# A change to a kernel

A Trainium2 kernel in Tile for eight cores. Each change is traced through the code before it is run; then its result is given, and at the end why.

## The inputs

From the reference program:

~~~python
D_MODEL = 1024
BATCH = 1
SEQ = 512
DEPTH = 2
N_MIXERS = 2
N_GLA_LAYERS = (DEPTH + 1) // 2
N_ATTN_LAYERS = DEPTH // 2
GRID_W = 64
GLA_HEADS = 4
GLA_KEY_DIM = D_MODEL // 2
GLA_VAL_DIM = D_MODEL
GLA_DK = GLA_KEY_DIM // GLA_HEADS
GLA_DV = GLA_VAL_DIM // GLA_HEADS
GLA_GATE_RANK = 16
GLA_GATE_NORMALIZER = 16.0
GLA_CHUNK = 64
GLA_IN_DIM = 2 * GLA_KEY_DIM + 2 * GLA_VAL_DIM + 2 * GLA_GATE_RANK
ATTN_HEAD_DIM = 128
ATTN_Q_HEADS = D_MODEL // ATTN_HEAD_DIM
ATTN_KV_HEADS = 2
ATTN_GROUP = ATTN_Q_HEADS // ATTN_KV_HEADS
ATTN_QKV_DIM = (ATTN_Q_HEADS + 2 * ATTN_KV_HEADS) * ATTN_HEAD_DIM
QUERY_BLOCK = 128
ROPE_THETA = 10000.0
ROPE_PAIRS_PER_AXIS = ATTN_HEAD_DIM // 4
D_FF = 2816
CONV_WIDTH = 3
NORM_EPS = 1e-6
kernel_name = 'hybrid_gla_gqa2drope_convffn_encoder'
_drawn_inputs = setup_float32
def setup_float32(seed: int = 0) -> dict:
    key = jax.random.key(0)
    ks = jax.random.split(key, 20)
    nrm = lambda k, shape, s: jax.random.normal(k, shape, jnp.float32) * s
    NG, NA = N_GLA_LAYERS, N_ATTN_LAYERS
    return {
        'x': nrm(ks[0], (BATCH, SEQ, D_MODEL), 1.0),
        'norm_mix': 1.0 + nrm(ks[1], (DEPTH, D_MODEL), 0.01),
        'norm_ffn': 1.0 + nrm(ks[2], (DEPTH, D_MODEL), 0.01),
        'gla_w_in': nrm(ks[3], (NG, D_MODEL, GLA_IN_DIM), D_MODEL ** -0.5),
        'gla_w_gate_up_f': nrm(ks[4], (NG, GLA_GATE_RANK, GLA_KEY_DIM), GLA_GATE_RANK ** -0.5),
        'gla_b_gate_f': nrm(ks[5], (NG, GLA_KEY_DIM), 0.1),
        'gla_w_gate_up_b': nrm(ks[6], (NG, GLA_GATE_RANK, GLA_KEY_DIM), GLA_GATE_RANK ** -0.5),
        'gla_b_gate_b': nrm(ks[7], (NG, GLA_KEY_DIM), 0.1),
        'gla_norm': 1.0 + nrm(ks[8], (NG, GLA_DV), 0.01),
        'gla_w_out': nrm(ks[9], (NG, GLA_VAL_DIM, D_MODEL), GLA_VAL_DIM ** -0.5),
        'attn_w_qkv': nrm(ks[10], (NA, D_MODEL, ATTN_QKV_DIM), D_MODEL ** -0.5),
        'attn_q_norm': 1.0 + nrm(ks[11], (NA, ATTN_HEAD_DIM), 0.01),
        'attn_k_norm': 1.0 + nrm(ks[12], (NA, ATTN_HEAD_DIM), 0.01),
        'attn_w_out': nrm(ks[13], (NA, ATTN_Q_HEADS * ATTN_HEAD_DIM, D_MODEL),
                          (ATTN_Q_HEADS * ATTN_HEAD_DIM) ** -0.5),
        'ffn_w_up': nrm(ks[14], (DEPTH, D_MODEL, 2 * D_FF), D_MODEL ** -0.5),
        'ffn_w_conv': nrm(ks[15], (DEPTH, CONV_WIDTH, 2 * D_FF), CONV_WIDTH ** -0.5),
        'ffn_b_conv': nrm(ks[16], (DEPTH, 2 * D_FF), 0.01),
        'ffn_w_down': nrm(ks[17], (DEPTH, D_FF, D_MODEL), D_FF ** -0.5),
    }
def setup_float32(seed=0):
    import zlib
    import numpy as np
    out = dict(_drawn_inputs(seed))
    spreads = {}
    factors = {'norm_mix': 4.313,
     'norm_ffn': 5.795,
     'gla_b_gate_f': 2.853,
     'gla_b_gate_b': 2.903,
     'gla_norm': 8.0,
     'attn_q_norm': 38.552,
     'attn_k_norm': 45.035,
     'ffn_b_conv': 16.48}
    for name, (base, spread) in spreads.items():
        noise = np.random.default_rng([zlib.crc32(name.encode()), seed]).standard_normal(out[name].shape)
        drawn = base * np.exp(spread * noise) if base else spread * noise
        out[name] = __import__('jax').numpy.asarray(drawn.astype(out[name].dtype))
    for name, factor in factors.items():
        out[name] = (out[name] * factor).astype(out[name].dtype)
    return out
def setup_inputs():
    return {k: jnp.asarray(v).astype(jnp.bfloat16) for k, v in setup_float32(0).items()}
~~~

## The kernel

This version passes the check below. Parts that the changes do not touch are left out, as marked.

~~~python
import numpy as np
import ml_dtypes
import concourse.bass as bass
from concourse import mybir
F32 = mybir.dt.float32
F16 = mybir.dt.float16
BF = mybir.dt.bfloat16
U8 = mybir.dt.uint8
AF = mybir.ActivationFunctionType
ALU = mybir.AluOpType
MESH = ("core_a", "core_b", "hbm")
S, D, NQ = 512, 1024, 4
HT = 256
EPS = 1e-6
ASC = 1.0 / 16.0
def input_shard_spec():
    head = ("core_a", "core_b")
    return {
        "ffn_w_down": (None, MESH, None),
        "gla_w_gate_up_f": (None, None, head),
        "gla_w_gate_up_b": (None, None, head),
        "gla_b_gate_f": (None, head),
        "gla_b_gate_b": (None, head),
        "gla_norm": (None, "hbm"),
    }
def _consts():
    p = np.arange(128)
    rot = np.zeros((128, 128), np.float32)
    for d in range(64):
        rot[d + 64, d] = -1.0
        rot[d, d + 64] = 1.0
    le = (p[:, None] <= p[None, :]).astype(np.float32)
    ge = (p[:, None] >= p[None, :]).astype(np.float32)
    mf = (p <= 63).astype(np.float32)[:, None]
    mb = (p >= 64).astype(np.float32)[:, None]
    tri = np.concatenate([le - mf, ge - mb, mf - le, mb - ge, mf, mb, -mf, -mb], 1).astype(np.float16)
    t = np.arange(S)
    inv = 10000.0 ** (-np.arange(32, dtype=np.float64) / 32)
    ang = np.concatenate([(t // 64)[:, None] * inv, (t % 64)[:, None] * inv], 1).T
    ang = np.concatenate([ang, ang], 0)
    cs = np.concatenate([np.cos(ang), np.sin(ang)], 1).astype(np.float32)
    return tri, rot.astype(np.float16), cs, (1.0 - le).astype(np.uint8)
def kernel(tc, ins, outs):
    nc = tc.nc
    out = outs[0]
    V, A, G, PE, SP = nc.vector, nc.scalar, nc.gpsimd, nc.tensor, nc.sync
    tri_n, rot_n, cs_n, cm_n = _consts()
    tri_d = nc.inline_tensor(tri_n, name="c_tri")
    rot_d = nc.inline_tensor(rot_n, name="c_rot")
    cs_d = nc.inline_tensor(cs_n, name="c_cs")
    cm_d = nc.inline_tensor(cm_n, name="c_cm")
    pid = SP.partition_id()
    GR = [list(range(8))]
    from contextlib import ExitStack
    with ExitStack() as st:
        cp = st.enter_context(tc.sbuf_pool(name="cp", bufs=1))
        ps = st.enter_context(tc.psum_pool(name="ps", bufs=8))
        POOLQ = {}
        def T(shape, dt, name):
            return cp.tile(shape, dt, name=name)
        def Q(shape, dt, name):
            return POOLQ["q"].tile(shape, dt, name=name)
        def W(shape, dt, tag, bufs=2):
            return POOLQ["q"].tile(shape, dt, name=tag, tag=tag, bufs=bufs)
        def P(shape=(128, 512), dt=F32):
            return ps.tile(list(shape), dt, name="pp", tag="pp")
        gst = ExitStack()
        POOLQ["q"] = gst.enter_context(tc.sbuf_pool(name="gp", bufs=1))
        w_in = ins["gla_w_in"][0].rearrange("(c p) n -> p c n", p=128)
        wr = Q([128, 8, 32], BF, "wr")
        stg = T([32, 128], BF, "stg")
        A.dma_start(out=stg[0:16, :], in_=ins["norm_mix"].rearrange("a (c p) -> (a c) p", p=128))
        A.dma_start(out=wr[:], in_=w_in[:, :, 3072:3104])
        A.preload_act_table_set("natural_log_exp_and_others")
        xo = T([64, D], BF, "xo")
        SP.dma_start(out=xo[:], in_=ins["x"][0].rearrange("(h n) d -> h n d", h=2)[:, bass.ds(pid * 32, 32), :])
        zz = T([128, 512], BF, "zz")
        V.memset(zz[:], 0.0)
# ... lines 79 to 81 left out
        V.memset(wup_g[:], 0.0)
        rT = T([33, S], F16, "rT")
        V.memset(rT[32:33, :], 1.0)
        wq = Q([128, 8, 128], BF, "wq")
        wk_ = Q([128, 8, 128], BF, "wk_")
        SP.dma_start(out=wq[:], in_=w_in[:, :, bass.ds(hd * 128, 128)])
        SP.dma_start(out=wk_[:], in_=w_in[:, :, bass.ds(hd * 128 + 512, 128)])
        SP.dma_start(out=wup_g[0:16, 0, :], in_=ins["gla_w_gate_up_f"][0])
        SP.dma_start(out=wup_g[16:32, 1, :], in_=ins["gla_w_gate_up_b"][0])
        SP.dma_start(out=wup_g[32:33, 0, :], in_=ins["gla_b_gate_f"][:, :])
        SP.dma_start(out=wup_g[32:33, 1, :], in_=ins["gla_b_gate_b"][:, :])
        SP.dma_start(out=stg2[0:1, :], in_=ins["gla_norm"][:, :])
        identf = T([128, 128], F32, "identf")
        G.memset(identf[:], 1.0)
        G.affine_select(out=identf[:], in_=identf[:], pattern=[[-1, 128]], compare_op=ALU.is_equal, fill=0.0, base=0, channel_multiplier=1)
        cbf = T([128, 128], BF, "cbf")
        G.tensor_copy(cbf[:], identf[:])
        identh = T([128, 128], F16, "identh")
        onesb = T([128, 128], BF, "onesb")
        G.memset(onesb[:], 1.0)
# ... lines 102 to 105 left out
        G.dma_start(out=stg2[1:2, :], in_=ins["attn_q_norm"][:, :])
        G.dma_start(out=stg2[2:3, :], in_=ins["attn_k_norm"][:, :])
        G.dma_start(out=stg[16:32, :], in_=ins["norm_ffn"].rearrange("a (c p) -> (a c) p", p=128))
        G.tensor_copy(identh[:], identf[:])
        lsc = T([128, 1], F32, "lsc")
        G.memset(lsc[:], -0.5 * float(np.log(128.0)))
        def gate(dst, src):
            G.tensor_copy(dst, src)
        wv = Q([128, 8, 128], BF, "wv")
        wg = Q([128, 8, 128], BF, "wg")
        tri = Q([128, 516], F16, "tri")
        cm = Q([128, 128], U8, "cm")
        wo1 = cp.tile([128, 8, D], BF, name="wo1", tag="wo")
        wu, wd, cvt = [None, None], [None, None], [None, None]
        def load_ffn(i, src_gate=None):
            wu[i] = T([128, 8, 2, 352], BF, f"wu{i}")
            if src_gate is not None:
                gate(wu[i][0:1, 0, 1, 0:1], src_gate)
            src = ins["ffn_w_up"][i].rearrange("(c p) n -> p c n", p=128)
            for q in range(2):
                for a in (1, 0):
                    SP.dma_start(out=wu[i][:, 4 * q:4 * q + 4, a, :], in_=src[:, 4 * q:4 * q + 4, bass.ds(pid * 352 + a * 2816, 352)])
        def load_wd(i, src_gate=None):
            wd[i] = T([128, 3, D], BF, f"wd{i}")
            if src_gate is not None:
                gate(wd[i][0:1, 0, 0:1], src_gate)
            for q in range(2):
                SP.dma_start(out=wd[i][:, q, :], in_=ins["ffn_w_down"][i, 128 * q:128 * q + 128, :])
            SP.dma_start(out=wd[i][0:96, 2, :], in_=ins["ffn_w_down"][i, 256:352, :])
        kvh = pid // 4
        wqkv = T([128, 8, 384], BF, "wqkv")
        wq_src = ins["attn_w_qkv"][0].rearrange("(c p) n -> p c n", p=128)
        rotm = T([128, 128], F16, "rotm")
        ro = T([128, 8, 2, 32], BF, "ro")
        rog = T([128, 8, 2, 32], F32, "rog")
        hq = [T([128, 2, S], F16, f"hq{q}") for q in range(NQ)]
        h3 = [T([128, 2, S], F16, f"h3{q}") for q in range(NQ)]
        hall = [None] + [[T([128, 4, S], F16, f"hall{i}{q}") for q in range(2)] for i in (1, 2)]
        NR = [2, 4]
        rec = [[[T([128, 8, 8 // NR[h], 32], F16, f"rec{i}{h}{q}") for q in range(NR[h])] for h in range(2)] for i in range(2)]
        rat = [T([128, 8, 32], BF, f"rat{h}") for h in range(2)]
        oall_t = T([128, 8, 512], BF, "oall")
        oall = [[oall_t[64 * h + 32 * q:64 * h + 32 * q + 32] for q in range(2)] for h in range(2)]
        vec = T([128, 40], F32, "vec")
        nm = lambda i: vec[:, 8 * i:8 * i + 8]
        nf = lambda i: vec[:, 16 + 8 * i:24 + 8 * i]
        cv = [T([128, 6, 4], F32, f"cv{i}") for i in range(2)]
        for i in range(2):
            G.memset(cv[i][:], 0.0)
        cc = st.enter_context(tc.collective(
            replica_groups=GR, sems=44,
            shared_outs=[rT[0:32, :]] + oall[0] + oall[1] + [t[:] for l in [[ro, rog], h3, hq, rat] + hall[1:] + rec[0] + rec[1] for t in l]))
        sems = list(cc.sems)
        def bcast(dst, src, kind, pat):
            s = sems.pop(0)
            inc = cc.remote_dma_broadcast_einops(dst, src, remote_sem=s, **{kind: pat})
            cc.wait_inc(s, inc, acquire=[dst])
        def a2a(dst, src):
            bcast(dst, src, "rearrange", "R p S f -> S p R f")
        def gather(dst, src):
            bcast(dst, src, "repeat", "R p f -> S p R f")
        def gather_h(dst, src):
            bcast(dst.rearrange("p c (r t) -> p c r t", t=32), src, "repeat", "R p c t -> S p c R t")
        def gather_q(dst, src):
            bcast(dst[:].rearrange("p c (h r t) -> p c h r t", h=2, t=32), src.rearrange("p c (h t) -> p c h t", h=2), "repeat", "R p c h t -> S p c h R t")
        ENG = mybir.EngineType
        st.enter_context(tc.manual_schedule(engines={ENG.PE, ENG.Pool, ENG.SP}))
        def warm(n, src=None):
            p = P()
            for k in range(n):
                PE.matmul(p[:], lhsT=onesb[:], rhs=zz[:] if src is None else src, start=(k == 0), stop=(k == n - 1))
        f2 = lambda t: t[:].rearrange("p a b -> p (a b)")
        warm(9)
        ssa = Q([64, 4], F32, "ssa")
        j1 = Q([64, 512], BF, "ja")
        j2 = Q([64, 512], BF, "jb")
        A.activation(j1[:], xo[:, 0:512], AF.Square, accum_out=ssa[:, 0:1])
        V.scalar_tensor_tensor(out=j2[:], in0=xo[:, 512:1024], scalar=1.0, in1=xo[:, 512:1024], op0=ALU.mult, op1=ALU.mult, accum_out=ssa[:, 1:2])
        V.tensor_add(ssa[:, 2:3], ssa[:, 0:1], ssa[:, 1:2])
        A.activation(ssa[:, 3:4], ssa[:, 2:3], AF.Ln, bias=epsT[0:64, :], scale=1.0 / D)
        A.activation(ssa[:, 3:4], ssa[:, 3:4], AF.Exp, scale=-0.5)
        dg = Q([64, 64], F16, "dg")
        V.tensor_scalar(dg[:], cbf[0:64, 0:64], ssa[:, 3:4], None, op0=ALU.mult)
        pv = P()
        PE.matmul(pv[:, 0:16], lhsT=stg[0:16, :], rhs=cbf[0:16, 0:16], start=True, stop=True)
        V.tensor_copy(vec[:, 0:16], pv[:, 0:16])
        ph = P((128, 8, 64))
        for c in range(8):
            PE.matmul(ph[:, c, :], lhsT=xo[:, c * 128:(c + 1) * 128], rhs=dg[:], start=True, stop=True)
        hs0 = Q([128, 8, 64], F16, "hs0")
        for q in range(NQ):
            V.tensor_tensor(hs0[:, 2 * q:2 * q + 2, :], ph[:, 2 * q:2 * q + 2, :], vec[:, 2 * q:2 * q + 2].unsqueeze(2).to_broadcast([128, 2, 64]), op=ALU.mult)
        prr = P()
        for c in range(8):
            PE.matmul(prr[0:32, 0:64], lhsT=wr[:, c, :], rhs=hs0[:, c, :], start=(c == 0), stop=(c == 7))
        rs = Q([32, 64], F16, "rs")
        V.tensor_copy(rs[:], prr[0:32, 0:64])
        for q in range(NQ):
            if q == NQ - 1:
                bcast(rT[0:32, :].rearrange("p (h r t) -> p h r t", h=2, t=32), rs[:].rearrange("p (h t) -> p h t", h=2), "repeat", "R p h t -> S p h R t")
            gather_q(h3[q], hs0[:, 2 * q:2 * q + 2, :])
        warm(2, f2(hs0))
        h0 = [h3[c // 2][:, c % 2, :] for c in range(8)]
        g3 = h3[NQ - 2][0:1, 0, 0:1]
        gate(wv[0:1, 0, 0:1], g3)
        SP.dma_start(out=wv[:], in_=w_in[:, :, bass.ds(pid * 128 + 1024, 128)])
        SP.dma_start(out=tri[:], in_=tri_d[:])
        SP.dma_start(out=wg[:], in_=w_in[:, :, bass.ds(pid * 128 + 2048, 128)])
        SP.dma_start(out=cm[:], in_=cm_d[:])
# ... lines 215 to 222 left out
        def conv_mm(i):
            p = P()
            for m in range(6):
                a, k = divmod(m, 3)
                w = 128 if k < 2 else 96
                PE.matmul(p[0:w, m * 4:m * 4 + 4], lhsT=cvt[i][:, a, k * 128:k * 128 + w], rhs=cbf[0:4, 0:4], start=True, stop=True)
            return p
        def conv_evac(i, p):
            for m in range(6):
                w = 128 if m % 3 < 2 else 96
                V.tensor_scalar(cv[i][0:w, m, :], p[0:w, m * 4:m * 4 + 4], ASC if m < 3 else 1.0, None, op0=ALU.mult)
# ... lines 234 to 236 left out
        def pj(p, w, q, m=128):
            for c in (2 * q, 2 * q + 1):
                PE.matmul(p[0:m, :], lhsT=w[:, c, :], rhs=h0[c], start=(c == 0), stop=(c == 7))
# ... lines 240 to 254 left out
        V.scalar_tensor_tensor(out=zas[0][:], in0=zm(0), scalar=-2.0, in1=pzs[0][:], op0=ALU.mult, op1=ALU.add)
# ... lines 256 to 271 left out
        def vmm0(i):
            for c in range(8):
                PE.matmul(pvn[:, i, :], lhsT=h0[c][:, i * 128:(i + 1) * 128], rhs=wv[:, c, :], start=(c == 0), stop=(c == 7))
# ... lines 275 to 293 left out
        A.activation(f2(ki[0]), f2(pb[0]), AF.Exp, scale=1.0 / 16)
        A.activation(f2(ki[1]), f2(pb[1]), AF.Exp, scale=1.0 / 16)
        A.activation(f2(ep[0]), f2(pb[0]), AF.Exp, scale=-1.0 / 16)
        A.activation(f2(ep[1]), f2(pb[1]), AF.Exp, scale=-1.0 / 16)
# ... lines 298 to 316 left out
        CH = [[0, 1, 2], [3, 2, 1]]
        def ktr(d):
            pt = P((128, 4, 128))
            for n in CH[d]:
                PE.transpose(pt[:, n, :], ki[d][:, n, :], identf[:])
            A.copy(kin[d][:, d:d + 3, :], pt[:, d:d + 3, :])
        def scores(d):
            p = P((128, 4, 128))
            for n in range(4):
                PE.matmul(p[:, n, :], lhsT=ki[d][:, n, :], rhs=qd[d][:, n, :], start=True, stop=True)
            pa.append(p)
        def kvs(d):
            p = P((128, 4, 128))
            for n in CH[d]:
                PE.matmul(p[:, n, :], lhsT=kin[d][:, n, :], rhs=vb[:, n, :], start=True, stop=True)
            pkv.append(p)
        pa, pkv = [], []
        def state(d, k):
            n = CH[d][k]
            nx = n + 1 if d == 0 else n - 1
            if k == 0:
                V.tensor_tensor(Sp[d][:, 1 - d:4 - d, :], pkv[d][:, d:d + 3, :], Rx[:, d, d:d + 3].unsqueeze(2).to_broadcast([128, 3, 128]), op=ALU.mult)
            else:
                V.scalar_tensor_tensor(out=Sp[d][:, nx, :], in0=Sp[d][:, n, :], scalar=Rx[:, d, n:n + 1], in1=Sp[d][:, nx, :], op0=ALU.mult, op1=ALU.add)
# ... lines 341 to 362 left out
        V.scalar_tensor_tensor(out=f2(gg), in0=pg[:], scalar=vec[:, 32:33], in1=f2(gs), op0=ALU.mult, op1=ALU.mult)
# ... lines 364 to 366 left out
        for ns in ((0, 1), (2, 3)):
            po = P((128, 2, 128))
            terms = [(0, n) for n in ns if n > 0] + [(1, n) for n in reversed(ns) if n < 3]
            for d, n in terms:
                PE.matmul(po[:, n - ns[0], :], lhsT=Sp[d][:, n, :], rhs=qd[d][:, n, :], start=((d, n) == terms[0]), stop=False)
            pos.append((ns, po))
        for ns, po in pos:
            b = ns[0]
            for n in ns:
                PE.matmul(po[:, n - b, :], lhsT=vn[:, n, :], rhs=att[:, n, :], start=False, stop=(n == ns[1]))
            sl = slice(b * 128, b * 128 + 256)
            h = b // 2
            st_ = lambda ap: ap.rearrange("p (s t) -> p s t", t=32)
            A.activation(so[:, :, h, :], st_(f2(po)), AF.Square)
            V.tensor_mul(sog[:, :, h, :], st_(f2(po)), st_(f2(gg)[:, sl]))
        for d_, s_ in ((ro, so), (rog, sog)):
            a2a(d_[:].rearrange("p r h t -> p r (h t)"), s_[:].rearrange("p r h t -> p r (h t)"))
        cvp = conv_mm(0)
        conv_evac(0, cvp)
        conv_evac(1, conv_mm(1))
        gla.close()
        load_wd(0, rog[0:1, 0, 0, 0:1])
        warm(4)
        gst.close()
        POOLQ["q"] = st.enter_context(tc.sbuf_pool(name="lp", bufs=1, reuse_waits="tile"))
        def rstd_from(psum_ap, n, shape, name):
            r = W(shape, F32, name)
            A.activation(r[:], psum_ap, AF.Ln, bias=epsT[:], scale=1.0 / n)
            A.activation(r[:], r[:], AF.Exp, scale=-0.5)
            return r
        def resid(xo_):
            ps_ = []
            for q in range(2):
                p = P((128, 4, 32))
                PE.matmul(p[:], lhsT=identf[:], rhs=xo_[q], start=True, stop=False)
                ps_.append(p)
            return ps_
        def out_proj(wo, on, ps_, name, norm, mid=None):
            xs = []
            for q in range(2):
                p = ps_[q]
                if q == 1 and mid is not None:
                    mid()
                for j in range(4):
                    jj = q * 4 + j
                    for r in range(8):
                        PE.matmul(p[:, j, :], lhsT=wo[:, r, jj * 128:(jj + 1) * 128], rhs=on[:, r, :], start=False, stop=(j == 3 and r == 7))
                sq = W([128, 4, 32], BF, f"sq{q}")
                A.activation(sq[:], p[:], AF.Square)
                x = T([128, 4, 32], F32, f"{name}{q}")
                V.tensor_copy(x[:], p[:])
                xs.append(x[:])
                norm.feed(x, sq)
            return xs
        f3 = lambda ap: ap.rearrange("p a b -> p (a b)")
        class Norm:
            def __init__(self, wv_, dst, h):
                self.wv, self.dst, self.h = wv_, dst, h
                self.p = P()
                self.sq, self.xw = [], []
            def feed(self, x, sq=None):
                q = len(self.sq)
                if sq is None:
                    sq = W([128, 4, 32], BF, f"sq{q}")
                    A.activation(sq[:], x[:], AF.Square)
                xw = W([128, 4, 32], F32, f"xw{q}")
                G.tensor_tensor(xw[:], x[:], self.wv[:, 4 * q:4 * q + 4].unsqueeze(2).to_broadcast([128, 4, 32]), op=ALU.mult)
                self.sq.append(sq)
                self.xw.append(xw)
            def finish(self, fill=0):
                self.compute(fill)
                self.send()
            def compute(self, fill=0, newton=False):
                for q in range(2):
                    for c in range(4):
                        PE.matmul(self.p[:, 0:32], lhsT=onesb[:], rhs=self.sq[q][:, c, :], start=(q == 0 and c == 0), stop=(q == 1 and c == 3))
                if fill:
                    warm(fill)
                if newton:
                    xv = W([128, 32], F32, "nx")
                    V.tensor_scalar(xv[:], self.p[:, 0:32], 1.0 / D, EPS, op0=ALU.mult, op1=ALU.add)
                    yi = W([128, 32], mybir.dt.int32, "ny")
                    V.tensor_scalar(yi[:], xv[:].bitcast(mybir.dt.int32), 1, None, op0=ALU.logical_shift_right)
                    V.tensor_scalar(yi[:], yi[:], -1, 0x5F3759DF, op0=ALU.mult, op1=ALU.add)
                    r = yi[:].bitcast(F32)
                    for k in range(2):
                        na = W([128, 32], F32, "na")
                        G.tensor_tensor(na[:], r, r, op=ALU.mult)
                        G.tensor_tensor(na[:], na[:], xv[:], op=ALU.mult)
                        G.tensor_scalar(na[:], na[:], -0.5, 1.5, op0=ALU.mult, op1=ALU.add)
                        nb = W([128, 32], F32, "nb")
                        G.tensor_tensor(nb[:], na[:], r, op=ALU.mult)
                        r = nb[:]
                else:
                    r = rstd_from(self.p[:, 0:32], D, [128, 32], "rn")[:]
                self.r = r
            def send(self):
                hs = W([128, 8, 32], F16, "hs")
                for q in range(2):
                    V.tensor_tensor(hs[:, 4 * q:4 * q + 4, :], self.xw[q][:], self.r.unsqueeze(1).to_broadcast([128, 4, 32]), op=ALU.mult)
                    gather_h(self.dst[q][:, :, self.h * HT:(self.h + 1) * HT], hs[:, 4 * q:4 * q + 4, :])
        sqv = ro[:].rearrange("p (h two) a t -> p h two (a t)", two=2)
        p = P((128, 4, 64))
        for k in range(2):
            PE.matmul(p[:], lhsT=onesb[:], rhs=sqv[:, :, k, :], start=(k == 0), stop=(k == 1))
        res = []
        for q in range(NQ):
            px = P((128, 2, 64))
            for j in range(2):
                PE.matmul(px[:, j, :], lhsT=xo[:, (2 * q + j) * 128:(2 * q + j + 1) * 128], rhs=cbf[0:64, 0:64], start=(j == 0), stop=False)
            res.append(px)
        warm(2)
        r = rstd_from(p[:], 256, [128, 4, 64], "rg")
        on = W([128, 8, 64], F16, "on", bufs=1)
        onv = on[:].rearrange("p (h two) t -> p h two t", two=2)
        rgv = rog[:].rearrange("p (h two) a t -> p h two (a t)", two=2)
        for k in range(2):
            V.tensor_tensor(onv[:, :, k, :], rgv[:, :, k, :], r[:], op=ALU.mult)
        x1f = T([128, 8, 64], F32, "x1f")
        x1 = [[x1f[:, 4 * q:4 * q + 4, 32 * h:32 * h + 32] for q in range(2)] for h in range(2)]
        x2, x3 = [None, None], [None, None]
        pn = P()
        sqs, xws = [], []
        def ssq_q(q):
            for c in range(2):
                PE.matmul(pn[:, 0:64], lhsT=onesb[:], rhs=sqs[q][:, c, :], start=(q == 0 and c == 0), stop=(q == NQ - 1 and c == 1))
        for q in range(NQ):
            p = res[q]
            for j in range(2):
                jj = q * 2 + j
                for r_ in range(8):
                    PE.matmul(p[:, j, :], lhsT=wo1[:, r_, jj * 128:(jj + 1) * 128], rhs=on[:, r_, :], start=False, stop=(j == 1 and r_ == 7))
            sq = W([128, 2, 64], BF, f"sq1{q}", bufs=1)
            A.activation(sq[:], p[:], AF.Square)
            V.tensor_copy(x1f[:, 2 * q:2 * q + 2, :], p[:])
            xw = W([128, 2, 64], F32, f"xw1{q}", bufs=1)
            G.tensor_tensor(xw[:], x1f[:, 2 * q:2 * q + 2, :], nf(0)[:, 2 * q:2 * q + 2].unsqueeze(2).to_broadcast([128, 2, 64]), op=ALU.mult)
            sqs.append(sq)
            xws.append(xw)
            if q > 1:
                ssq_q(q - 2)
        ssq_q(2)
        ssq_q(3)
        warm(6)
        r = rstd_from(pn[:, 0:64], D, [128, 64], "rn1")
        hs = W([128, 8, 64], F16, "hs1", bufs=1)
        for q in range(NQ):
            V.tensor_tensor(hs[:, 2 * q:2 * q + 2, :], xws[q][:], r[:].unsqueeze(1).to_broadcast([128, 2, 64]), op=ALU.mult)
            gather_q(hq[q], hs[:, 2 * q:2 * q + 2, :])
        warm(2, f2(hs))
        cst = Q([128, 2 * S], F32, "cst")
        cosT = cst[:, 0:S]
        sinT = cst[:, S:2 * S]
        wo2l = []
        wo2 = cp.tile([128, 8, D], BF, name="wo2", tag="wo")
        wo2l.append(wo2)
        g0 = hq[3][0:1, 0, S - 1:S]
        gate(wqkv[0:1, 0, 128:129], g0)
        SP.dma_start(out=wqkv[:, :, 128:256], in_=wq_src[:, :, bass.ds(kvh * 128 + 1024, 128)])
        gate(wqkv[0:1, 0, 0:1], g0)
        SP.dma_start(out=wqkv[:, :, 0:128], in_=wq_src[:, :, bass.ds(pid * 128, 128)])
        gate(wqkv[0:1, 0, 256:257], g0)
        SP.dma_start(out=wqkv[:, :, 256:384], in_=wq_src[:, :, bass.ds(kvh * 128 + 1280, 128)])
        SP.dma_start(out=rotm[:], in_=rot_d[:])
        gate(cst[0:1, 0:1], g0)
        SP.dma_start(out=cst[:], in_=cs_d[:])
        wosrc2 = ins["attn_w_out"][0].rearrange("(c p) n -> p c n", p=128)
        def load_wo2(qs, g):
            for q in qs:
                gate(wo2l[0][0:1, 2 * q, 0:1], g)
                SP.dma_start(out=wo2l[0][:, 2 * q:2 * q + 2, :], in_=wosrc2[:, 2 * q:2 * q + 2, :])
        load_wo2([0], g0)
        def ffn(i, hl, hook_b, hook_a1, hook_a2, hook_a3):
            c_ = cv[i]
            tc.keep_in_program_order(A.preload_act_table_set("silu_and_others"))
            man = ExitStack()
            man.enter_context(tc.manual_schedule(engines={ENG.DVE, ENG.Activation}))
            acts = [Q([128, S], F16, f"act{i}{k}") for k in range(3)]
            kw = [128, 128, 96]
            def up(p, k, a, lo, hi, o=0):
                w = kw[k]
                for c in range(8):
                    PE.matmul(p[0:w, o:o + hi - lo], lhsT=wu[i][:, c, a, k * 128:k * 128 + w], rhs=hl[c][:, lo:hi], start=(c == 0), stop=(c == 7))
            us, sgs = {}, {}
            def conv_id(h, k, a, pu):
                w, m = kw[k], a * 3 + k
                u = W([128, HT], F32, f"u{a}", bufs=2)
                us[a] = u
                A.activation(u[0:w, :], pu[a][0:w, h:h + HT], AF.Identity, bias=c_[0:w, m, 3:4], scale=c_[0:w, m, 1:2])
            def acc0(h, k, a, pu):
                w, m, f = kw[k], a * 3 + k, 1 - h
                V.scalar_tensor_tensor(out=us[a][0:w, f:HT], in0=pu[a][0:w, 0:HT - f], scalar=c_[0:w, m, 0:1], in1=us[a][0:w, f:HT], op0=ALU.mult, op1=ALU.add)
            def acc1(h, k, a, pu):
                w, m, l = kw[k], a * 3 + k, HT - h
                V.scalar_tensor_tensor(out=us[a][0:w, 0:l], in0=pu[a][0:w, 1 + h:1 + h + l], scalar=c_[0:w, m, 2:3], in1=us[a][0:w, 0:l], op0=ALU.mult, op1=ALU.add)
            def silu(k):
                w = kw[k]
                sgs[0] = W([128, HT], F32, "sg", bufs=2)
                A.activation(sgs[0][0:w, :], us[1][0:w, :], AF.Silu)
            def amul(h, k):
                w = kw[k]
                (G if k < 2 else V).tensor_mul(acts[k][0:w, h * HT:(h + 1) * HT], us[0][0:w, :], sgs[0][0:w, :])
            def conv(h, k, pu):
                conv_id(h, k, 1, pu)
                conv_id(h, k, 0, pu)
                acc0(h, k, 1, pu)
                acc0(h, k, 0, pu)
                acc1(h, k, 1, pu)
                silu(k)
                acc1(h, k, 0, pu)
                amul(h, k)
            def dmm(h, pd, j, k, start, stop):
                PE.matmul(pd[:, j % 2, :], lhsT=wd[i][0:kw[k], k, j * 128:(j + 1) * 128], rhs=acts[k][0:kw[k], h * HT:(h + 1) * HT], start=start, stop=stop)
            snd = [[W([128, 8, 8 // NR[h], 32], F16, f"snd{h}{q}", bufs=1) for q in range(NR[h])] for h in range(2)]
            def evac(h, jp, pd):
                n = 4 // NR[h]
                q, o = jp // n, jp % n
                dst = snd[h][q][:, :, 2 * o:2 * o + 2, :].rearrange("p s c t -> p c s t")
                srcv = pd[:].rearrange("p c (s t) -> p c s t", t=32)
                if jp % 2 == 0:
                    A.copy(dst, srcv)
                else:
                    V.tensor_copy(dst, srcv)
                if o == n - 1:
                    a2a(rec[i][h][q][:].rearrange("p r c t -> p r (c t)"), snd[h][q][:].rearrange("p r c t -> p r (c t)"))
            pus = [{1: P(), 0: P()} for _ in range(3)]
            if hook_b is None:
                w = kw[0]
                for q in range(NQ):
                    for k in (0, 1):
                        for a in (1, 0):
                            for c in (2 * q, 2 * q + 1):
                                PE.matmul(pus[k][a][0:w, 0:HT + 1], lhsT=wu[i][:, c, a, k * 128:k * 128 + w], rhs=hl[c][:, 0:HT + 1], start=(c == 0), stop=(c == 7))
            else:
                for a in (1, 0):
                    up(pus[0][a], 0, a, 0, HT)
                up(pus[1][1], 1, 1, 0, HT)
                for a in (1, 0):
                    up(pus[0][a], 0, a, HT, HT + 1, HT)
                up(pus[1][0], 1, 0, 0, HT)
                for a in (1, 0):
                    up(pus[1][a], 1, a, HT, HT + 1, HT)
            conv(0, 0, pus[0])
            conv(0, 1, pus[1])
            for a in (1, 0):
                up(pus[2][a], 2, a, 0, HT + 1)
            conv(0, 2, pus[2])
            def down(h):
                pds = [P((128, 2, HT)) for _ in range(4)]
                for k in range(2):
                    for j in range(8):
                        dmm(h, pds[j // 2], j, k, j % 2 == 0 and k == 0, False)
                for j in range(8):
                    dmm(h, pds[j // 2], j, 2, False, j % 2 == 1)
                    if j % 2:
                        evac(h, j // 2, pds[j // 2])
            pu = {1: P(), 0: P()}
            for a in (1, 0):
                up(pu[a], 0, a, HT - 1, S)
            conv(1, 0, pu)
            down(0)
            pu = {1: P(), 0: P()}
            for a in (1, 0):
                up(pu[a], 1, a, HT - 1, S)
            conv(1, 1, pu)
            pu = {1: P(), 0: P()}
            up(pu[1], 2, 1, HT - 1, S)
            conv_id(1, 2, 1, pu)
            acc0(1, 2, 1, pu)
            hook_a1()
            acc1(1, 2, 1, pu)
            up(pu[0], 2, 0, HT - 1, S)
            conv_id(1, 2, 0, pu)
            silu(2)
            acc0(1, 2, 0, pu)
            hook_a2()
            acc1(1, 2, 0, pu)
            amul(1, 2)
            down(1)
            warm(3)
            hook_a3()
            man.close()
            if hook_b is None:
                tc.keep_in_program_order(A.preload_act_table_set("natural_log_exp_and_others"))
        def reduce_q(i, h, q):
            py = P((128, 4, 32))
            n = NR[h] // 2
            w = 4 // n
            for z in range(n):
                for r in range(8):
                    PE.matmul(py[:, z * w:(z + 1) * w, :], lhsT=identh[:], rhs=rec[i][h][q * n + z][:, r], start=(r == 0), stop=(r == 7))
            return py
        def ffn_reduce(h, xt, name, norm):
            xs = []
            for q in range(2):
                py = reduce_q(0, h, q)
                xn = T([128, 4, 32], F32, f"{name}{q}")
                V.scalar_tensor_tensor(out=xn[:], in0=py[:], scalar=1.0 / ASC, in1=xt[q], op0=ALU.mult, op1=ALU.add)
                xs.append(xn[:])
                norm.feed(xn)
            return xs
        nA = []
        def red_a1():
            load_wo2([1, 2], rec[0][0][1][0:1, 0, 0, 0:1])
            nA.append(Norm(nm(1), hall[1], 0))
            x2[0] = ffn_reduce(0, x1[0], "x2a", nA[0])
        def red_a2():
            nA[0].compute(newton=True)
        ffn(0, [hq[c // 2][:, c % 2, :] for c in range(8)], None, red_a1, red_a2, lambda: nA[0].send())
        hl = hall[1]
        attn = ExitStack()
        attn.enter_context(tc.manual_schedule(engines={ENG.DVE, ENG.Activation}))
        kT = Q([128, S], F16, "kT")
        qT = Q([128, S], F16, "qT")
        va = Q([128, 4, 128], BF, "va")
        rq = W([128, 4], F32, "rq", bufs=1)
        nrq = W([128, 4], F32, "nrq", bufs=1)
        def proj(cols, h):
            p = P()
            for c in range(8):
                PE.matmul(p[:, 0:HT], lhsT=wqkv[:, c, cols:cols + 128], rhs=hl[c // 4][:, c % 4, h * HT:(h + 1) * HT], start=(c == 0), stop=(c == 7))
            return p
        def vproj(h):
            p = P((128, 2, 128))
            for i in range(2):
                t0 = h * HT + i * 128
                for c in range(8):
                    PE.matmul(p[:, i, :], lhsT=hl[c // 4][:, c % 4, t0:t0 + 128], rhs=wqkv[:, c, 256:384], start=(c == 0), stop=(c == 7))
            return p
        class Prep:
            def __init__(self, h):
                self.h, self.sl = h, slice(h * HT, (h + 1) * HT)
            def k1(self, pk):
                h = self.h
                self.sqk = W([128, HT], BF, f"sqk{h}", bufs=1)
                self.kw = W([128, HT], F16, f"kw{h}", bufs=1)
                A.activation(self.kw[:], pk[:, 0:HT], AF.Copy, scale=vec[:, 34:35])
                A.activation(self.sqk[:], pk[:, 0:HT], AF.Square)
            def k2(self):
                self.prk = P()
                PE.matmul(self.prk[:, 0:HT], lhsT=rotm[:], rhs=self.kw[:], start=True, stop=True)
                self.pss = P()
                PE.matmul(self.pss[:, 0:HT], lhsT=onesb[:], rhs=self.sqk[:], start=True, stop=True)
                self.t1k = W([128, HT], F32, "u1", bufs=2)
                G.tensor_tensor(self.t1k[:], self.kw[:], cosT[:, self.sl], op=ALU.mult)
            def k3(self):
                self.k3a()
                self.k3b()
            def k3a(self):
                t2k = W([128, HT], F32, "u0", bufs=2)
                V.tensor_tensor(t2k[:], self.prk[:, 0:HT], sinT[:, self.sl], op=ALU.mult)
                self.rk = W([128, HT], F32, "sg")
                A.activation(self.rk[:], self.pss[:, 0:HT], AF.Ln, bias=epsT[:], scale=1.0 / 128)
                A.activation(self.rk[:], self.rk[:], AF.Exp, scale=-0.5)
                V.tensor_add(self.t1k[:], self.t1k[:], t2k[:])
            def k3b(self):
                V.tensor_tensor(kT[:, self.sl], self.t1k[:], self.rk[:], op=ALU.mult)
            def q1(self, pq):
                h = self.h
                self.pq = pq
                self.qw = W([128, HT], F16, f"qw{h}", bufs=1)
                A.activation(self.qw[:], pq[:, 0:HT], AF.Copy, scale=vec[:, 33:34])
            def q1b(self):
                self.sqq = W([128, HT], BF, f"sqq{self.h}", bufs=1)
                A.activation(self.sqq[:], self.pq[:, 0:HT], AF.Square)
            def q2(self):
                self.prq = P()
                PE.matmul(self.prq[:, 0:HT], lhsT=rotm[:], rhs=self.qw[:], start=True, stop=True)
                self.t1q = W([128, HT], F32, "u1", bufs=2)
                G.tensor_tensor(self.t1q[:], self.qw[:], cosT[:, self.sl], op=ALU.mult)
            def q3a(self):
                self.t2q = W([128, HT], F32, "u0", bufs=2)
                V.tensor_tensor(self.t2q[:], self.prq[:, 0:HT], sinT[:, self.sl], op=ALU.mult)
            def q3b(self):
                V.tensor_add(qT[:, self.sl], self.t1q[:], self.t2q[:])
            def q4(self):
                self.psq = P()
                for i in range(2):
                    PE.matmul(self.psq[:, i:i + 1], lhsT=self.sqq[:, i * 128:(i + 1) * 128], rhs=onesb[:, 0:1], start=True, stop=True)
            def q5(self):
                h = self.h
                A.activation(rq[:, 2 * h:2 * h + 2], self.psq[:, 0:2], AF.Ln, bias=epsT[:], scale=1.0 / 128)
                A.activation(rq[:, 2 * h:2 * h + 2], rq[:, 2 * h:2 * h + 2], AF.Exp, scale=-0.5, bias=lsc[:])
                G.tensor_scalar(nrq[:, 2 * h:2 * h + 2], rq[:, 2 * h:2 * h + 2], -1.0, None, op0=ALU.mult)
        a_, b_ = Prep(0), Prep(1)
        nrm = Norm(nm(1), hall[1], 1)
# ... lines 753 to 788 left out
        def score(i):
            psc.append(P())
            PE.matmul(psc[i][:], lhsT=qT[:, i * 128:(i + 1) * 128], rhs=kT[:], start=True, stop=True)
        def smax(i):
            V.reduce_max(mx[i][:, 0:1], psc[i][:], axis=mybir.AxisListType.X)
        def sexp(i):
            V.tensor_mul(mx[i][:, 1:2], mx[i][:, 0:1], nrq[:, i:i + 1])
            A.activation(pr_[i][:], psc[i][:], AF.Exp, bias=mx[i][:, 1:2], scale=rq[:, i:i + 1], accum_out=mx[i][:, 2:3])
        def sdiag(i):
            V.reciprocal(mx[i][:, 3:4], mx[i][:, 2:3])
            V.tensor_scalar(dga[i][:], cbf[:], mx[i][:, 3:4], None, op0=ALU.mult)
        def ptr(i):
            p = P((128, 4, 128))
            for kb in range(4):
                PE.matmul(p[:, kb, :], lhsT=pr_[i][:, kb * 128:(kb + 1) * 128], rhs=dga[i][:], start=True, stop=True)
            return p
        def pv_mm(po, i):
            for kb in range(4):
                PE.matmul(po[:, (i % 2) * 128:(i % 2 + 1) * 128], lhsT=va[:, kb, :], rhs=pT[i][:, kb, :], start=(kb == 0), stop=(kb == 3))
# ... lines 808 to 815 left out
        b_.q5()
        warm(3)
        A.copy(va[:, 2:4, :], pv_[:])
        sdiag(0)
        p0 = ptr(0)
        sdiag(1)
        p1 = ptr(1)
        warm(1)
        V.tensor_copy(pT[0][:], p0[:])
        A.copy(pT[1][:], p1[:])
        smax(2)
        sexp(2)
# ... lines 828 to 834 left out
        V.tensor_copy(f2(oat[0]), poA[:, 0:256])
        a2a(rat[0][:], oat[0][:])
        sdiag(2)
        p2 = ptr(2)
        sdiag(3)
        p3 = ptr(3)
        A.copy(pT[2][:], p2[:])
        V.tensor_copy(pT[3][:], p3[:])
        nrm = Norm(nf(1), hall[2], 0)
        def send_b():
            poB = P()
            pv_mm(poB, 2)
            pv_mm(poB, 3)
            V.tensor_copy(f2(oat[1]), poB[:, 0:256])
            a2a(rat[1][:], oat[1][:])
        x3[0] = out_proj(wo2l[0], rat[0], resA, "x3a", nrm, send_b)
        attn.close()
        nrm.finish(fill=2)
        nrm = Norm(nf(1), hall[2], 1)
        x3[1] = out_proj(wo2l[0], rat[1], resB, "x3b", nrm)
        nrm.finish(fill=2)
        outv = out[0].rearrange("(h r p) d -> h p r d", h=2, p=32)
        def out_q(h, q):
            py = reduce_q(1, h, q)
            t = Q([128, 4, 32], BF, f"x4b{h}{q}")
            V.scalar_tensor_tensor(out=t[:], in0=py[:], scalar=1.0 / ASC, in1=x3[h][q], op0=ALU.mult, op1=ALU.add)
            return t
        def out_tr(h, q, t):
            pt = P((128, 512), BF)
            for c in range(4):
                PE.transpose(pt[0:32, c * 128:(c + 1) * 128], t[:, c, :], cbf[:])
            os_ = os_t[64 * h + 32 * q:64 * h + 32 * q + 32, :]
            if (h, q) == (1, 0):
                V.tensor_copy(os_, pt[0:32, :])
            else:
                A.copy(os_, pt[0:32, :])
            gather(oall[h][q], os_)
        def out_dma(eng, h, q):
            eng.dma_start(out=outv[h][:, :, q * 512:(q + 1) * 512], in_=oall[h][q])
        x4 = []
        os_t = Q([128, 512], BF, "os")
        def out_a1():
            x4.extend([out_q(0, 0), out_q(0, 1)])
        def out_a2():
            out_tr(0, 0, x4[0])
            out_tr(0, 1, x4[1])
        def out_a3():
            for q in range(2):
                gate(oall[0][q][0:1, 0, 0:1], oall[0][q][0:1, 0, 0:1])
                out_dma(SP, 0, q)
        ffn(1, [hall[2][c // 4][:, c % 4, :] for c in range(8)], True, out_a1, out_a2, out_a3)
        t0 = out_q(1, 0)
        t1 = out_q(1, 1)
        out_tr(1, 0, t0)
        out_dma(SP, 1, 0)
        out_tr(1, 1, t1)
        out_dma(SP, 1, 1)
~~~

## The check

Each version is built for the chip and then run in the instruction-level simulator with its race detector on. The run must end, and the outputs must be finite and agree with the reference within bounds. A version can fail by a data race, a semaphore race, a deadlock, NaN or inf, wrong values, a read of memory that it has not written, or a refusal by the build. The simulator fills memory that was never written with NaN and refuses most reads of bytes that still belong to an earlier tile. Tile gives a tile its slot at its first write; tiles of one tag take their slots in the order in which the code first writes them, while other ready work may be reordered; a deadlock over slots is found when the kernel is built.

## Change 1, to the kernel above

~~~diff
--- before.py
+++ after.py
@@ -39,12 +39,17 @@
     ang = np.concatenate([(t // 64)[:, None] * inv, (t % 64)[:, None] * inv], 1).T
     ang = np.concatenate([ang, ang], 0)
     cs = np.concatenate([np.cos(ang), np.sin(ang)], 1).astype(np.float32)
-    return tri, rot.astype(np.float16), cs, (1.0 - le).astype(np.uint8)
+    e = np.zeros((128, 2, 32), np.float16)
+    for i in range(128):
+        for a in range(2):
+            e[i, a, 16 * a + i % 16] = 1.0
+    return e, tri, rot.astype(np.float16), cs, (1.0 - le).astype(np.uint8)
 def kernel(tc, ins, outs):
     nc = tc.nc
     out = outs[0]
     V, A, G, PE, SP = nc.vector, nc.scalar, nc.gpsimd, nc.tensor, nc.sync
-    tri_n, rot_n, cs_n, cm_n = _consts()
+    e_n, tri_n, rot_n, cs_n, cm_n = _consts()
+    e_d = nc.inline_tensor(e_n, name="c_e")
     tri_d = nc.inline_tensor(tri_n, name="c_tri")
     rot_d = nc.inline_tensor(rot_n, name="c_rot")
     cs_d = nc.inline_tensor(cs_n, name="c_cs")
@@ -136,13 +141,15 @@
         wqkv = T([128, 8, 384], BF, "wqkv")
         wq_src = ins["attn_w_qkv"][0].rearrange("(c p) n -> p c n", p=128)
         rotm = T([128, 128], F16, "rotm")
+        esum = T([128, 2, 32], F16, "esum")
         ro = T([128, 8, 2, 32], BF, "ro")
         rog = T([128, 8, 2, 32], F32, "rog")
         hq = [T([128, 2, S], F16, f"hq{q}") for q in range(NQ)]
         h3 = [T([128, 2, S], F16, f"h3{q}") for q in range(NQ)]
         hall = [None] + [[T([128, 4, S], F16, f"hall{i}{q}") for q in range(2)] for i in (1, 2)]
         NR = [2, 4]
-        rec = [[[T([128, 8, 8 // NR[h], 32], F16, f"rec{i}{h}{q}") for q in range(NR[h])] for h in range(2)] for i in range(2)]
+        rec = [[[T([128, 8, 8 // NR[h], 32], F16, f"rec{h}{q}") for q in range(NR[h])] for h in range(2)]]
+        rtk = [[[T([128, 512], F16, f"rtk{h}{q}{a}") for a in range(2)] for q in range(2)] for h in range(2)]
         rat = [T([128, 8, 32], BF, f"rat{h}") for h in range(2)]
         oall_t = T([128, 8, 512], BF, "oall")
         oall = [[oall_t[64 * h + 32 * q:64 * h + 32 * q + 32] for q in range(2)] for h in range(2)]
@@ -154,7 +161,7 @@
             G.memset(cv[i][:], 0.0)
         cc = st.enter_context(tc.collective(
             replica_groups=GR, sems=44,
-            shared_outs=[rT[0:32, :]] + oall[0] + oall[1] + [t[:] for l in [[ro, rog], h3, hq, rat] + hall[1:] + rec[0] + rec[1] for t in l]))
+            shared_outs=[rT[0:32, :]] + oall[0] + oall[1] + [t[:] for l in [[ro, rog], h3, hq, rat] + hall[1:] + rec[0] + rtk[0] + rtk[1] for t in l]))
         sems = list(cc.sems)
         def bcast(dst, src, kind, pat):
             s = sems.pop(0)
@@ -415,8 +422,10 @@
                 A.activation(sq[:], p[:], AF.Square)
                 x = T([128, 4, 32], F32, f"{name}{q}")
                 V.tensor_copy(x[:], p[:])
-                xs.append(x[:])
                 norm.feed(x, sq)
+                xh = T([128, 4, 32], F16, f"{name}h{q}")
+                G.tensor_scalar(xh[:], x[:], ASC, None, op0=ALU.mult)
+                xs.append(xh)
             return xs
         f3 = lambda ap: ap.rearrange("p a b -> p (a b)")
         class Norm:
@@ -528,6 +537,7 @@
         gate(wqkv[0:1, 0, 256:257], g0)
         SP.dma_start(out=wqkv[:, :, 256:384], in_=wq_src[:, :, bass.ds(kvh * 128 + 1280, 128)])
         SP.dma_start(out=rotm[:], in_=rot_d[:])
+        SP.dma_start(out=esum[:], in_=e_d[:])
         gate(cst[0:1, 0:1], g0)
         SP.dma_start(out=cst[:], in_=cs_d[:])
         wosrc2 = ins["attn_w_out"][0].rearrange("(c p) n -> p c n", p=128)
@@ -565,7 +575,11 @@
                 A.activation(sgs[0][0:w, :], us[1][0:w, :], AF.Silu)
             def amul(h, k):
                 w = kw[k]
-                (G if k < 2 else V).tensor_mul(acts[k][0:w, h * HT:(h + 1) * HT], us[0][0:w, :], sgs[0][0:w, :])
+                o, a, b = acts[k][0:w, h * HT:(h + 1) * HT], us[0][0:w, :], sgs[0][0:w, :]
+                if i == 1:
+                    o = o.rearrange("p (two s t) -> p s two t", two=2, t=16)
+                    a, b = (z.rearrange("p (s two t) -> p s two t", two=2, t=16) for z in (a, b))
+                (G if k < 2 else V).tensor_mul(o, a, b)
             def conv(h, k, pu):
                 conv_id(h, k, 1, pu)
                 conv_id(h, k, 0, pu)
@@ -577,7 +591,10 @@
                 amul(h, k)
             def dmm(h, pd, j, k, start, stop):
                 PE.matmul(pd[:, j % 2, :], lhsT=wd[i][0:kw[k], k, j * 128:(j + 1) * 128], rhs=acts[k][0:kw[k], h * HT:(h + 1) * HT], start=start, stop=stop)
-            snd = [[W([128, 8, 8 // NR[h], 32], F16, f"snd{h}{q}", bufs=1) for q in range(NR[h])] for h in range(2)]
+            if i == 0:
+                snd = [[W([128, 8, 8 // NR[h], 32], F16, f"snd{h}{q}", bufs=1) for q in range(NR[h])] for h in range(2)]
+            else:
+                snd = [[[Q([128, 512], F16, f"snt{h}{q}{a}") for a in range(2)] for q in range(2)] for h in range(2)]
             def evac(h, jp, pd):
                 n = 4 // NR[h]
                 q, o = jp // n, jp % n
@@ -611,7 +628,28 @@
             for a in (1, 0):
                 up(pus[2][a], 2, a, 0, HT + 1)
             conv(0, 2, pus[2])
+            def down_t(h):
+                parts = [(q, a, lo, n) for q in range(2) for a in range(2)
+                         for lo, n in (((0, 256), (256, 256)) if h == 1 and q == 1 and a == 1 else ((0, 512),))]
+                pds = [P() for _ in parts]
+                def mm(z, k):
+                    q, a, lo, n = parts[z]
+                    PE.matmul(pds[z][:, 0:n], lhsT=acts[k][0:kw[k], h * HT + a * 128:h * HT + a * 128 + 128], rhs=wd[i][0:kw[k], k, q * 512 + lo:q * 512 + lo + n], start=(k == 0), stop=(k == 2))
+                for k in range(2):
+                    for z in range(len(parts)):
+                        mm(z, k)
+                for z, (q, a, lo, n) in enumerate(parts):
+                    mm(z, 2)
+                    dst = snd[h][q][a][:, lo:lo + n]
+                    if z % 2 == 0:
+                        A.copy(dst, pds[z][:, 0:n])
+                    else:
+                        V.tensor_copy(dst, pds[z][:, 0:n])
+                    if lo + n == 512:
+                        bcast(rtk[h][q][a][:], snd[h][q][a][:], "rearrange", "R (S t) f -> S (R t) f")
             def down(h):
+                if i == 1:
+                    return down_t(h)
                 pds = [P((128, 2, HT)) for _ in range(4)]
                 for k in range(2):
                     for j in range(8):
@@ -643,7 +681,6 @@
             acc1(1, 2, 0, pu)
             amul(1, 2)
             down(1)
-            warm(3)
             hook_a3()
             man.close()
             if hook_b is None:
@@ -852,40 +889,42 @@
         nrm.finish(fill=2)
         nrm = Norm(nf(1), hall[2], 1)
         x3[1] = out_proj(wo2l[0], rat[1], resB, "x3b", nrm)
-        nrm.finish(fill=2)
+        nrm.finish(fill=1)
         outv = out[0].rearrange("(h r p) d -> h p r d", h=2, p=32)
-        def out_q(h, q):
-            py = reduce_q(1, h, q)
-            t = Q([128, 4, 32], BF, f"x4b{h}{q}")
-            V.scalar_tensor_tensor(out=t[:], in0=py[:], scalar=1.0 / ASC, in1=x3[h][q], op0=ALU.mult, op1=ALU.add)
-            return t
-        def out_tr(h, q, t):
-            pt = P((128, 512), BF)
-            for c in range(4):
-                PE.transpose(pt[0:32, c * 128:(c + 1) * 128], t[:, c, :], cbf[:])
-            os_ = os_t[64 * h + 32 * q:64 * h + 32 * q + 32, :]
-            if (h, q) == (1, 0):
-                V.tensor_copy(os_, pt[0:32, :])
+        os_t = Q([128, 512], BF, "os")
+        def osv(h, q):
+            return os_t[64 * h + 32 * q:64 * h + 32 * q + 32, :]
+        def out_x(h, q, lo, n):
+            p = P()
+            for c in range(lo // 128, (lo + n) // 128):
+                PE.matmul(p[0:32, c * 128 - lo:c * 128 - lo + 128], lhsT=x3[h][q][:, c, :], rhs=identh[:], start=(c * 128 == lo), stop=False)
+            return p
+        def out_s(p, h, q, a, lo, n):
+            PE.matmul(p[0:32, 0:n], lhsT=esum[:, a, :], rhs=rtk[h][q][a][:, lo:lo + n], start=False, stop=(a == 1))
+        def out_e(on_act, p, h, q, lo, n):
+            dst = osv(h, q)[:, lo:lo + n]
+            if on_act:
+                A.activation(dst, p[0:32, 0:n], AF.Copy, scale=1.0 / ASC)
             else:
-                A.copy(os_, pt[0:32, :])
-            gather(oall[h][q], os_)
+                V.tensor_scalar(dst, p[0:32, 0:n], 1.0 / ASC, None, op0=ALU.mult)
         def out_dma(eng, h, q):
             eng.dma_start(out=outv[h][:, :, q * 512:(q + 1) * 512], in_=oall[h][q])
-        x4 = []
-        os_t = Q([128, 512], BF, "os")
         def out_a1():
-            x4.extend([out_q(0, 0), out_q(0, 1)])
-        def out_a2():
-            out_tr(0, 0, x4[0])
-            out_tr(0, 1, x4[1])
-        def out_a3():
             for q in range(2):
-                gate(oall[0][q][0:1, 0, 0:1], oall[0][q][0:1, 0, 0:1])
+                p = out_x(0, q, 0, 512)
+                for a in range(2):
+                    out_s(p, 0, q, a, 0, 512)
+                out_e(q == 0, p, 0, q, 0, 512)
+                gather(oall[0][q], osv(0, q))
                 out_dma(SP, 0, q)
-        ffn(1, [hall[2][c // 4][:, c % 4, :] for c in range(8)], True, out_a1, out_a2, out_a3)
-        t0 = out_q(1, 0)
-        t1 = out_q(1, 1)
-        out_tr(1, 0, t0)
-        out_dma(SP, 1, 0)
-        out_tr(1, 1, t1)
-        out_dma(SP, 1, 1)
+        ffn(1, [hall[2][c // 4][:, c % 4, :] for c in range(8)], True, out_a1, lambda: None, lambda: None)
+        pieces = [(q, lo) for q in range(2) for lo in (0, 256)]
+        pp_ = [out_x(1, q, lo, 256) for q, lo in pieces]
+        for q in range(2):
+            for a in range(2):
+                for z in (2 * q, 2 * q + 1):
+                    out_s(pp_[z], 1, q, a, pieces[z][1], 256)
+            for z in (2 * q, 2 * q + 1):
+                out_e(z % 2 == 0, pp_[z], 1, q, pieces[z][1], 256)
+            gather(oall[1][q], osv(1, q))
+            out_dma(SP, 1, q)
~~~

### Trace

1. The hunks in order.
- `_consts` gains `e` [128, 2, 32] fp16, with `e[i, a, 16*a + i%16] = 1`; `kernel` unpacks five values and adds `e_d`.
- `esum` [128, 2, 32] fp16 is new. `rec` shrinks to the first layer. `rtk[h][q][a]`, eight tiles of [128, 512] fp16, is new and replaces `rec[1]` in `shared_outs`.
- `out_proj` returns fp16 tiles `xh` = ASC·x instead of fp32 APs.
- `esum` is loaded on SP.
- `amul` views its three operands through rearranges when `i == 1`.
- `snd` for `i == 1` becomes eight `snt` tiles of [128, 512] fp16.
- `down_t` replaces `down` for `i == 1`: tokens on PSUM partitions, channels on columns, sent with `"R (S t) f -> S (R t) f"`.
- `warm(3)` goes, and one `fill` drops from 2 to 1.
- The output tail is rewritten with `out_x`, `out_s`, `out_e`; the hooks `out_a2` and `out_a3` become empty.

2. Constants. `return e, tri, rot, cs, cm` matches `e_n, tri_n, rot_n, cs_n, cm_n`. Row i=0 has ones at [0,0] and [1,16]; i=17 at [0,1] and [1,17]; i=127 at [0,15] and [1,31]. With `lhsT=esum[:, a, :]` the product sums, for output row 16a+t, the partitions i with i%16 = t, which are eight partitions R·16+t. That is the sum over ranks. `esum[:]` and `e_d[:]` have equal shapes, both fp16, and the SP load writes every byte long before the first `out_s`.

3. Is a removed name still read? `rec[1]` was read by `reduce_q(1, ...)` and by `evac` at i=1. The first is gone from the tail. For i=1, `down` returns `down_t(h)` before `evac` can be reached. `reduce_q(0, ...)` still indexes `rec[0]`, which exists. `x4`, `out_tr` and `out_q` have no printed users left. The left-out lines cannot be checked for `rec[1]`.

4. Semaphores. One `sems.pop(0)` per broadcast, over the printed sends: h3 4, rT 1, ro and rog 2, hq 4, hall1 2, rec0 2+4=6, rat 2, hall2 4, rtk 8, oall 4. That is 37 against `sems=44`, so the list does not run out on these sends; the hidden lines would have to add eight more. Each broadcast has its own semaphore, so no wait can be met by another send's increments.

5. `out_proj`. `norm.feed(x, sq)` still gets fp32 `x`. `xh` is made by GpSimd from SBUF to SBUF, which is legal, and every element is written. Consumers use `x3[h][q][:, c, :]` on a tile. `out_x` takes lhsT [128, 32] fp16 and `identh` [128, 128] fp16, giving [32, 128]: tokens by channels. Scale: ASC·x3 plus the partial sums (already carrying ASC through `conv_evac` for m < 3), then multiplied by 1/ASC. The scales agree.

6. PSUM flags. `out_x(1, q, 256, 256)` runs c=2 with start at columns 0..127, then c=3 without start at 128..255. The PSUM page states that a start clears the bits of the whole bank on the written quadrant, so c=3 overwrites clear bits, and `out_s` then adds to both. In `out_x(0, q, 0, 512)` the same holds for c=0..3. In `down_t` each part has its own `P()`, start at k=0, stop at k=2. No two open groups share a bank.

7. Can the eight PSUM slots block? `down_t(0)` needs four, `down_t(1)` five: (0,0), (0,1), (1,0), (1,1,0..255), (1,1,256..511). The four `pp_` tiles come after these in PE order. Their slots free up as A and V copy earlier parts, and those copies wait only for matmuls already issued. In `out_a1` the two tiles wait for `rtk[0]`, sent by `down_t(0)` on every core earlier in program order. No cycle appears in the printed lines.

8. Space. `snt` adds 8·1024 = 8192 bytes, `esum` 128; `rtk` (8192) equals the old `rec[1]` (2·2048 + 4·1024 = 8192); `xh` adds 4·256 = 1024 and the four `x4b` tiles of 256 go. The total cannot be formed with lines left out; the large printed tiles come to roughly 150 KiB of about 208.

9. Which token does each row carry? `hall[2]` is filled by `gather_h` with `"p c (r t) -> p c r t"`, t=32: column h·256 + r·32 + t is token t of rank r. So core S owns, in half h, local tokens 32S..32S+31, and `x3[h][q]` column j is local token 32S+j. `outv` with p=32 agrees.

10. The send. `down_t` uses `lhsT=acts[k][..., h*HT + a*128 : +128]`, so PSUM partition m holds acts column a·128+m. The pattern `"R (S t) f -> S (R t) f"` splits m as S·16+t (128 = 8·16) and puts it in core S at partition R·16+t. `out_s` places it in row 16a+t. So for correctness acts column a·128 + S·16 + t must hold local token 32S + 16a + t. A permutation has to happen somewhere, and `amul` is the place.

11. `amul` at i=1: `o = o.rearrange("p (two s t) -> p s two t", two=2, t=16)` and `a, b = (z.rearrange("p (two s t) -> p s two t", two=2, t=16) ...)`. With 256 columns s=8. For o, index (s, two, t) is column two·128 + s·16 + t. For a and b the same index is also column two·128 + s·16 + t. Trips: (0,0,0) writes 0 from 0; (0,1,0) writes 128 from 128; (3,1,5) writes 181 from 181; (7,1,15) writes 255 from 255. Does any operand use the other grouping, with s outermost, column 32s+16·two+t? None does. The product walks in another order but moves nothing: acts column c holds u column c.

12. Is u already permuted? `conv_id` reads `pu[a][0:w, h:h+HT]` in order, and `acc0`/`acc1` shift by one column, so u is in natural token order, as the convolution needs. `up` reads `hl[c][:, lo:hi]` contiguously. No permutation exists upstream.

13. Consequence. Row 16a+t on core S receives the FFN sum of local token a·128+16S+t, added to the residual of token 32S+16a+t. S=0: a=0 agrees for rows 0..15; a=1 gives token 128 against 16. S=3, a=1, t=5: token 181 against 117. S=7: a=0 gives 112 against 224, while a=1 gives 240 against 240 and agrees. So only 32 of 256 tokens per half are right. The rest carry another token's FFN output, finite but unrelated, on both halves and all channels.

14. Remaining places. `oall` is read by `out_dma` after `gather`'s `wait_inc(..., acquire=[dst])`; the dropped `gate` on itself took no other wait with it. `out_e` covers all 32 rows and 512 columns of each `osv`, so `gather` reads written bytes. ScalarE and VectorE read PSUM and write SBUF, which is legal. `warm(3)` wrote only its own bank. `amul` views have three free dims on SBUF operands.

15. Weighing. No refusal, race or cycle shows in the printed lines. The identity rearrange in `amul` is certain on every schedule: the FFN contribution of most tokens lands on the wrong token. The second FFN's input is normed with weights near 5.8, so its output is not small beside the residual, and the mismatch should far exceed a bound. The forecast is a run that ends with finite but wrong outputs.

Verdict before the run: it gives wrong values (chance of passing: 3 in 100).

### Result

The version passed the check.

## Why change 1 passed

A near version read memory that it had not written, or went out of bounds:

~~~text
concourse.bass_interp.WorkerFailure: Worker process crashed during simulation: 1 (exit code 1), 2 (exit code 1), 3 (exit code 1), 4 (exit code 1), 5 (exit code 1), 6 (exit code 1), 7 (exit code 1), 8 (exit code 1)
Worker 1 raised RuntimeError: Attempt to read data for sbuf tensor rtk100_178 (id: 54) accessed memory that's uninitialized
(The other workers' errors are in this exception's `raised`, and on stderr.)
~~~

From that version to this one:

~~~diff
--- before.py
+++ after.py
@@ -918,5 +918,5 @@
                 gather(oall[0][q], osv(0, q))
                 out_dma(SP, 0, q)
-                ffn(1, [hall[2][c // 4][:, c % 4, :] for c in range(8)], True, out_a1, lambda: None, lambda: None)
+        ffn(1, [hall[2][c // 4][:, c % 4, :] for c in range(8)], True, out_a1, lambda: None, lambda: None)
         pieces = [(q, lo) for q in range(2) for lo in (0, 256)]
         pp_ = [out_x(1, q, lo, 256) for q, lo in pieces]
~~~

The riskiest place is the token order. The send pattern `"R (S t) f -> S (R t) f"` and `esum` place `acts` column a·128 + 16S + t in row 16a + t of core S, while `x3` holds local token 32S + 16a + t there. `amul` reconciles them: `o` is viewed as `"p (two s t) -> p s two t"`, and `a` and `b` as `"p (s two t) -> p s two t"`. For S=3, a=1, t=5 it writes column 181 from column 117, which is 32·3 + 16 + 5. The residual and the sum then meet on one token; no run shown here varies these views.

The near version shows a second condition, that the sends exist at all. There the call `ffn(1, ...)` stood in the `for q` loop of `out_a1`, a hook that only that call runs. So neither was ever executed, `down_t` never ran, and no `rtk` tile was sent. The tail still ran, and its first `out_s(pp_[z], 1, q, a, ...)` read `rtk[1][0][0]`, the `rtk100` of the message. At the level of `pieces`, the call precedes the tail, and the broadcast's `cc.wait_inc(s, inc, acquire=[dst])`, which executes nothing itself, makes this core's later reads of `dst` wait for the count. In the near version no such count was declared for an `rtk` tile, so the reads had nothing to wait for. The rule comes from the code and the message: bytes must be sent before they are read.

On a chip. No chip run of this version is shown, and a pass in the simulator leaves that open.

The trace in hindsight. Step 11 went wrong. It quoted the view of `a` and `b` as `"p (two s t) -> p s two t"`, the same as that of `o`, and stated that no operand uses the other grouping. The inputs are grouped `(s two t)`, column 32s + 16·two + t, which is exactly the grouping the step asked about. A look back at the `amul` hunk would have shown it; so would the question why three views should be added for a product that moves nothing.

Step 13 inherits the slip. Its rows and sums are right for an identity copy, but S=3, a=1, t=5 really receives token 117, not 181. Steps 10 and 12 stand: a permutation is needed and `amul` is the only place for it. The forecast of step 15 falls with step 13; its remark that no refusal, race or cycle shows still holds.

No step asked whether `ffn(1, ...)` is called at the kernel's own level, outside `out_a1`, which is what makes the `rtk` tiles written before the reads in `out_s`; step 7 took it for granted.

To carry over. When a change replaces a transpose by a permuted write, compare the grouping string of each operand character by character before calling the copy an identity. When work moves into hooks, check that the call that runs them stands outside them.
